# A change to a kernel

A Trainium2 kernel in Tile for eight cores. Each change is traced through the code before it is run; then its result is given, and at the end why.

## The inputs

From the reference program:

~~~python
D_MODEL = 2048
BATCH = 1
SEQ = 256
DEPTH = 2
N_MIXERS = 2
N_S5 = (DEPTH + 1) // 2
N_CONV = DEPTH // 2
S5_GROUP = 16
S5_GROUPS = D_MODEL // S5_GROUP
S5_STATE = 64
S5_CHUNK = 128
DT_MIN = 1e-3
DT_MAX = 1e-1
CONV_WIDTH = 31
D_FF = ((8 * D_MODEL + 3 * 256 - 1) // (3 * 256)) * 256
ALPHA = (2 * DEPTH) ** 0.25
BETA = (8 * DEPTH) ** -0.25
LN_EPS = 1e-5
N_MOD = 6
kernel_name = 'hybrid_s5_conformer_conv_deepnorm_adaln'
_drawn_inputs = setup_float32
def setup_float32(seed: int = 0) -> dict:
    key = jax.random.key(0)
    ks = jax.random.split(key, 24)
    f32 = jnp.float32
    D, G, P, I, F, W = D_MODEL, S5_GROUPS, S5_STATE, S5_GROUP, D_FF, CONV_WIDTH
    nrm = lambda k, shape, s: jax.random.normal(k, shape, f32) * s
    n_idx = jnp.arange(P, dtype=f32)
    return {
        'x': nrm(ks[0], (BATCH, SEQ, D), 1.0),
        'c': nrm(ks[1], (BATCH, D), 1.0),
        'ada_w': nrm(ks[2], (DEPTH, D, N_MOD * D), 0.1 * D ** -0.5),
        'ada_b': nrm(ks[3], (DEPTH, N_MOD * D), 0.01),
        'ln_g': 1.0 + nrm(ks[4], (DEPTH, 2, D), 0.01),
        'ln_b': nrm(ks[5], (DEPTH, 2, D), 0.01),
        's5_lam_re': -0.5 + nrm(ks[6], (N_S5, G, P), 0.01),
        's5_lam_im': math.pi * n_idx + nrm(ks[7], (N_S5, G, P), 0.01),
        's5_log_dt': jax.random.uniform(ks[8], (N_S5, G), f32, math.log(DT_MIN), math.log(DT_MAX)),
        's5_b_re': nrm(ks[9], (N_S5, G, P, I), (2 * I) ** -0.5),
        's5_b_im': nrm(ks[10], (N_S5, G, P, I), (2 * I) ** -0.5),
        's5_c_re': nrm(ks[11], (N_S5, G, I, P), (2 * P) ** -0.5),
        's5_c_im': nrm(ks[12], (N_S5, G, I, P), (2 * P) ** -0.5),
        's5_d': nrm(ks[13], (N_S5, D), 1.0),
        's5_w_glu': nrm(ks[14], (N_S5, D, 2 * D), BETA * D ** -0.5),
        'cv_w_pw1': nrm(ks[15], (N_CONV, D, 2 * D), D ** -0.5),
        'cv_w_dw': nrm(ks[16], (N_CONV, W, D), W ** -0.5),
        'cv_b_dw': nrm(ks[17], (N_CONV, D), 0.01),
        'cv_norm_g': 1.0 + nrm(ks[18], (N_CONV, D), 0.01),
        'cv_norm_b': nrm(ks[19], (N_CONV, D), 0.01),
        'cv_w_pw2': nrm(ks[20], (N_CONV, D, D), BETA * D ** -0.5),
        'ffn_w_gu': nrm(ks[21], (DEPTH, D, 2 * F), D ** -0.5),
        'ffn_w_down': nrm(ks[22], (DEPTH, F, D), BETA * F ** -0.5),
    }
def setup_float32(seed=0):
    import zlib
    import numpy as np
    out = dict(_drawn_inputs(seed))
    spreads = {}
    factors = {'ada_b': 6.92,
     'ln_g': 2.769,
     'ln_b': 2.701,
     's5_lam_re': 64.0,
     's5_lam_im': 64.0,
     's5_log_dt': 64.0,
     's5_b_re': 64.0,
     's5_b_im': 64.0,
     's5_c_re': 64.0,
     's5_c_im': 64.0,
     'cv_b_dw': 8.0,
     'cv_norm_g': 64.0,
     'cv_norm_b': 64.0}
    for name, (base, spread) in spreads.items():
        noise = np.random.default_rng([zlib.crc32(name.encode()), seed]).standard_normal(out[name].shape)
        drawn = base * np.exp(spread * noise) if base else spread * noise
        out[name] = __import__('jax').numpy.asarray(drawn.astype(out[name].dtype))
    for name, factor in factors.items():
        out[name] = (out[name] * factor).astype(out[name].dtype)
    return out
def setup_inputs():
    return {k: jnp.asarray(v).astype(jnp.bfloat16) for k, v in setup_float32(0).items()}
~~~

## The kernel

This version passes the check below. Parts that the changes do not touch are left out, as marked.

~~~python
import math
from concourse import bass, mybir
BF = mybir.dt.bfloat16
F32 = mybir.dt.float32
I32 = mybir.dt.int32
I16 = mybir.dt.int16
ALU = mybir.AluOpType
ACTF = mybir.ActivationFunctionType
AX = mybir.AxisListType
GROUPS = [list(range(8))]
CORES = ("core_a", "core_b", "hbm")
D = 2048
SEQ = 256
FF = 5632
FL = FF // 8
W = 31
ALPHA = 4 ** 0.25
EPS = 1e-5
T8 = 8
NC_ = 32
def input_shard_spec():
    return {
# ... lines 23 to 37 left out
    }
def kernel(tc, ins, outs):
    from contextlib import ExitStack
    with ExitStack() as es:
        es.enter_context(tc.manual_schedule(engines={mybir.EngineType.PE, mybir.EngineType.Pool, mybir.EngineType.DVE, mybir.EngineType.Activation}))
        _kernel(tc, ins, outs, es)
def _kernel(tc, ins, outs, es):
    nc = tc.nc
    V, S, G, PE, SP = nc.vector, nc.scalar, nc.gpsimd, nc.tensor, nc.sync
# ... lines 47 to 49 left out
    wpool = es.enter_context(tc.sbuf_pool(name="wts", bufs=1))
    psum = es.enter_context(tc.psum_pool(name="ps", bufs=1))
    def ct(shape, dt, name):
        return cpool.tile(shape, dt, name=name, tag=name)
    def st(shape, dt, tag, bufs=2):
        return spool.tile(shape, dt, name=tag, tag=tag, bufs=bufs)
    def mmps(shape=(128, 512), dt=F32):
        return psum.tile(list(shape), dt, name="mm", tag="mm", bufs=6)
    def auxps(shape=(128, 512), dt=F32):
        return psum.tile(list(shape), dt, name="aux", tag="aux", bufs=2)
    crow = ct([16, 128], BF, "crow")
    SP.dma_start(out=crow[:], in_=ins["c"][0].rearrange("(k p) -> k p", p=128))
    braw = ct([128, 2, 8, 16], BF, "braw")
    pid = SP.partition_id()
    identf = ct([128, 128], F32, "identf")
    G.memset(identf[:], 0.0)
    G.affine_select(out=identf[:], in_=identf[:], compare_op=ALU.not_equal, fill=1.0, base=0, pattern=[[-1, 128]], channel_multiplier=1)
    ident = ct([128, 128], BF, "ident")
    vrow = ct([128, 128], BF, "vrow")
    V.memset(vrow[:], 0.0)
    V.tensor_copy(ident[:], identf[:])
    NK = 41
    kvi = ct([128, NK], F32, "kvi")
    G.iota(kvi[:, 0:9], [[1, 9]], base=0, channel_multiplier=0, allow_small_or_imprecise_dtypes=True)
    G.iota(kvi[:, 9:41], [[8, 32]], base=0, channel_multiplier=0, allow_small_or_imprecise_dtypes=True)
    onesf = ct([128, 128], F32, "onesf")
    V.memset(onesf[:], 1.0)
    invd = ct([128, 1], F32, "invd")
    V.memset(invd[:], 1.0 / D)
    mhalf = ct([128, 1], F32, "mhalf")
    V.memset(mhalf[:], -0.5)
    ZC = st([128, 2, 2, 8, 8, 2, 16], BF, "big16", 1)
    Zp, CW = ZC[:, 0], ZC[:, 1]
    Cp = ct([128, 2, 8, 2, 16], BF, "Cp")
    V.memset(Cp[:], 0.0)
# ... lines 85 to 87 left out
    AHEAD = 700 * 1024
    gate = [None]
    def wload(out, in_):
        d = SP.dma_start(out=out, in_=in_)
        size = 2 * math.prod(out.shape)
        ahead = 0
        if gate[0] is not None:
            tc.add_manual_dep(d.ins, gate[0].ins.name, sync_dep, reason="exchange first")
            gate[0] = None
        for prev, n in reversed(hist):
            if ahead >= AHEAD:
                tc.add_manual_dep(d.ins, prev.ins.name, sync_dep, reason="dma queue depth")
                break
            ahead += n
        hist.append((d, size))
        return d
    dtrow = ct([8, 2], BF, "dtrow")
    S.dma_start(out=dtrow[:], in_=ins["s5_log_dt"][0].rearrange("(a e) -> a e", e=2))
    lamrow = ct([8, 2, 128], BF, "lamrow")
    S.dma_start(out=lamrow[:, 0, :], in_=ins["s5_lam_re"][0].rearrange("(a e) p -> a (e p)", e=2))
    S.dma_start(out=lamrow[:, 1, :], in_=ins["s5_lam_im"][0].rearrange("(a e) p -> a (e p)", e=2))
    craw = ct([128, 2, 2, 2, 64], BF, "craw")
    for ri, nm in enumerate(("s5_c_re", "s5_c_im")):
# ... lines 111 to 114 left out
    OFF = {}
    o = 24
    for nm, n in (("s5_d", 2), ("ln_g", 8), ("ln_b", 8), ("cv_b_dw", 2), ("cv_w_dw", 62), ("cv_norm_g", 2), ("cv_norm_b", 2)):
        OFF[nm] = o
        o += n
    def load_vrow():
        own = bass.ds(pid * 256, 256)
        SP.dma_start(out=vrow[0:24, :], in_=ins["ada_b"].rearrange("l (m n) -> (l m) n", m=6)[:, own].rearrange("a (j n) -> a j n", n=128))
        G.dma_start(out=vrow[24:26, :], in_=ins["s5_d"].rearrange("l (j n) -> (l j) n", n=128))
        for nm in ("ln_g", "ln_b"):
            SP.dma_start(out=vrow[OFF[nm] : OFF[nm] + 8, :], in_=ins[nm].rearrange("l t n -> (l t) n")[:, own].rearrange("a (j n) -> a j n", n=128))
        G.dma_start(out=vrow[OFF["cv_b_dw"] : OFF["cv_b_dw"] + 2, :], in_=ins["cv_b_dw"].rearrange("l (j n) -> (l j) n", n=128))
        G.dma_start(out=vrow[OFF["cv_w_dw"] : OFF["cv_w_dw"] + 62, :], in_=ins["cv_w_dw"].rearrange("l t (j n) -> (l t j) n", n=128))
    def slot():
        return wpool.tile([128, 3072], BF, name="w", tag="w", bufs=12)
    def mslot():
        return wpool.tile([128, 2048], BF, name="m", tag="m", bufs=MSLOTS)
    MSLOTS = 9
    def load_mat(src):
        ts = []
        src = src.rearrange("(k p) n -> p k n", p=128)
        for q in range(2):
            t = mslot()[:].rearrange("p (k n) -> p k n", k=8)
            for e in range(2):
                wload(t[:, 4 * e : 4 * e + 4], src[:, 8 * q + 4 * e : 8 * q + 4 * e + 4, :])
            ts.append(t)
        return lambda k, c: ts[k // 8][:, k % 8, 128 * c : 128 * c + 128]
    def load_ada(l, m):
        return load_mat(ins["ada_w"][l, :, bass.ds(pid * 256 + m * 2048, 256)])
    def load_cols(w, off):
        return load_mat(w[:, bass.ds(pid * 256 + off, 256)])
    def load_gu(l):
        ts = [slot()[:, 0:2816].rearrange("p (k n) -> p k n", k=2) for _ in range(8)]
        for parts in (((0, 0, 384), (1, 0, 448)), ((0, 384, 704), (1, 448, 704))):
            for q, t in enumerate(ts):
                for gv, a, b in parts:
                    src = ins["ffn_w_gu"][l, 256 * q : 256 * q + 256, bass.ds(pid * FL + gv * FF + a, b - a)]
                    wload(t[:, :, gv * FL + a : gv * FL + b], src.rearrange("(k p) n -> p k n", p=128))
        return ts
    def load_down(l):
        ts = []
        for q in range(4):
            t = slot()
            w = ins["ffn_w_down"][l, :, 512 * q : 512 * q + 512]
            for a, b in ((0, 3), (3, 5)):
                wload(t[:, 512 * a : 512 * b].rearrange("p (k n) -> p k n", k=b - a), w[64 + 128 * a : 64 + 128 * b].rearrange("(k p) n -> p k n", p=128))
            G.memset(t[0:64, 2560:3072], 0.0)
            wload(t[64:128, 2560:3072], w[0:64, :])
            ts.append(t)
        return ts
    SP.dma_start(out=braw[:, 0], in_=ins["s5_b_re"][0].rearrange("(a e) p i -> (e p) a i", e=2))
    SP.dma_start(out=braw[:, 1], in_=ins["s5_b_im"][0].rearrange("(a e) p i -> (e p) a i", e=2))
    w_sc = load_ada(0, 1)
    load_vrow()
    for nm in ("cv_norm_g", "cv_norm_b"):
# ... lines 170 to 189 left out
    V.tensor_tensor(out=lrt[:], in0=lam[:], in1=dt[:].unsqueeze(1).broadcast_to([128, 2, 8]), op=ALU.mult)
    bK = [128, NK, 8]
    tA, tB_, tC = (slot()[:].bitcast(F32) for _ in range(3))
    v3 = lambda t, i: t[:, 328 * i : 328 * i + 328].rearrange("p (k a) -> p k a", a=8)
    angr, Emag, ang, nr = (v3(tA, i) for i in range(4))
    sn, cs = v3(tB_, 0), v3(tB_, 1)
    MAGIC = 12582912.0
    CW1 = 6.28125
    CW2 = 2 * math.pi - CW1
    PI_ = 3.1415925
# ... lines 200 to 203 left out
        V.tensor_tensor(out=ang[:, k], in0=lrt[:, 1, :].unsqueeze(1).broadcast_to(sh_), in1=kb, op=ALU.mult)
        yield
        V.tensor_scalar(out=nr[:, k], in0=ang[:, k], scalar1=1.0 / (2 * math.pi), scalar2=MAGIC, op0=ALU.mult, op1=ALU.add)
        yield
        V.tensor_scalar(out=nr[:, k], in0=nr[:, k], scalar1=MAGIC, scalar2=None, op0=ALU.subtract)
        yield
        V.scalar_tensor_tensor(out=ang[:, k], in0=nr[:, k], scalar=-CW1, in1=ang[:, k], op0=ALU.mult, op1=ALU.add)
        yield
        V.scalar_tensor_tensor(out=ang[:, k], in0=nr[:, k], scalar=-CW2, in1=ang[:, k], op0=ALU.mult, op1=ALU.add)
        yield
        V.tensor_scalar(out=ang[:, k], in0=ang[:, k], scalar1=PI_, scalar2=-PI_, op0=ALU.min, op1=ALU.max)
    def tables_b(a, b):
        k = slice(a, b)
        S.activation(cs[:, k], ang[:, k], ACTF.Sin, scale=0.5)
        S.activation(sn[:, k], ang[:, k], ACTF.Sin)
        S.activation(cs[:, k], cs[:, k], ACTF.Square)
        V.tensor_scalar(out=cs[:, k], in0=cs[:, k], scalar1=-2.0, scalar2=1.0, op0=ALU.mult, op1=ALU.add)
    V.tensor_tensor(out=angr, in0=lrt[:, 0, :].unsqueeze(1).broadcast_to(bK), in1=kvi[:].unsqueeze(2).broadcast_to(bK), op=ALU.mult)
# ... lines 222 to 225 left out
    V.tensor_tensor(out=den[:], in0=lam[:], in1=lam[:], op=ALU.mult)
    next(ta)
    rden = ct([128, 8], F32, "rden")
    V.tensor_tensor(out=rden[:], in0=den[:, 0], in1=den[:, 1], op=ALU.add)
# ... lines 230 to 233 left out
    V.tensor_tensor(out=rl[:], in0=lam[:], in1=rden[:].unsqueeze(1).broadcast_to([128, 2, 8]), op=ALU.mult)
    next(ta)
    ch = ct([128, 16], F32, "ch")
    V.tensor_scalar(out=ch[:], in0=psc[:, 0:16], scalar1=0.5, scalar2=None, op0=ALU.mult)
    next(ta, None)
    cact = ct([128, 16], BF, "cact")
    V.scalar_tensor_tensor(out=cact[:], in0=cth[:], scalar=1.0, in1=ch[:], op0=ALU.add, op1=ALU.mult)
    tables_b(0, 9)
    pw = ct([128, 2, 9, 8], F32, "pw")
    V.tensor_tensor(out=pw[:, 1], in0=Emag[:, 0:9, :], in1=sn[:, 0:9, :], op=ALU.mult)
    V.tensor_tensor(out=pw[:, 0], in0=Emag[:, 0:9, :], in1=cs[:, 0:9, :], op=ALU.mult)
    pwx = st([128, 2, 9, 8, 16], BF, "gz1", 1)
    G.tensor_copy(pwx[:, 1], pw[:, 1].unsqueeze(3).broadcast_to([128, 9, 8, 16]))
    Mbd = st([128, 2, 8, 128], BF, "gz0", 1)
    G.memset(Mbd[:], 0.0)
    G.memset(CW[:, 0], 0.0)
    for ri in range(2):
        S.copy(craw[:, ri, :, 1, :], craw[:, ri, :, 0, :])
    S.copy(pwx[:, 0], pw[:, 0].unsqueeze(3).broadcast_to([128, 9, 8, 16]))
    ai1 = pw[:, 1, 1, :]
    am1 = ct([128, 8], F32, "am1")
    cf = ct([128, 2, 8], F32, "cf")
    tcf = ct([128, 2, 8], F32, "tcf")
    V.tensor_tensor(out=tcf[:, 0], in0=ai1, in1=rl[:, 1], op=ALU.mult)
    V.tensor_scalar(out=am1[:], in0=pw[:, 0, 1, :], scalar1=1.0, scalar2=None, op0=ALU.subtract)
    V.tensor_tensor(out=cf[:, 1], in0=ai1, in1=rl[:, 0], op=ALU.mult)
    V.tensor_tensor(out=cf[:, 0], in0=am1[:], in1=rl[:, 0], op=ALU.mult)
    V.tensor_tensor(out=tcf[:, 1], in0=am1[:], in1=rl[:, 1], op=ALU.mult)
    V.tensor_tensor(out=cf[:, 0], in0=cf[:, 0], in1=tcf[:, 0], op=ALU.add)
    V.tensor_tensor(out=cf[:, 1], in0=cf[:, 1], in1=tcf[:, 1], op=ALU.subtract)
    sB = [128, 8, 16]
    Bb = ct([128, 2, 8, 16], BF, "Bb")
    tB = [ct(sB, F32, f"tB{i}") for i in range(4)]
    cr_ = cf[:, 0].unsqueeze(2).broadcast_to(sB)
    ci_ = cf[:, 1].unsqueeze(2).broadcast_to(sB)
    V.tensor_tensor(out=tB[0][:], in0=braw[:, 0], in1=cr_, op=ALU.mult)
    V.tensor_tensor(out=tB[2][:], in0=braw[:, 1], in1=cr_, op=ALU.mult)
    V.tensor_tensor(out=tB[1][:], in0=braw[:, 1], in1=ci_, op=ALU.mult)
    V.tensor_tensor(out=tB[3][:], in0=braw[:, 0], in1=ci_, op=ALU.mult)
    V.tensor_tensor(out=Bb[:, 0], in0=tB[0][:], in1=tB[1][:], op=ALU.subtract)
    V.tensor_tensor(out=Bb[:, 1], in0=tB[2][:], in1=tB[3][:], op=ALU.add)
    def cmul(dst, pk, x, E, ri, two, h=None):
        aa = slice(0, 8) if h is None else slice(4 * h, 4 * h + 4)
        sZ = [128, 8, aa.stop - aa.start, 16]
        pbc = lambda q: pwx[:, q, pk : pk + 8, aa]
        xbc = lambda q: x[:, q, aa].unsqueeze(1).broadcast_to(sZ)
        E.tensor_tensor(out=two[:, 0, :, aa], in0=pbc(0), in1=xbc(ri), op=ALU.mult)
        E.tensor_tensor(out=two[:, 1, :, aa], in0=pbc(1), in1=xbc(1 - ri), op=ALU.mult)
        for e in range(2):
            pp = slice(64 * e, 64 * e + 64)
            f = lambda t: t.rearrange("p k a i -> p (k a) i") if h is None else t
            E.tensor_tensor(out=f(dst[pp, ri, :, aa, e]), in0=f(two[pp, 0, :, aa]), in1=f(two[pp, 1, :, aa]), op=ALU.subtract if ri == 0 else ALU.add)
    Cc = ct([128, 2, 8, 16], BF, "Cc")
    ps = auxps((128, 2, 2, 128), BF)
    for ri in range(2):
        for h in range(2):
            PE.transpose(ps[:, ri, h, :], craw[:, ri, h].rearrange("p d q -> p (d q)"), ident[:])
    for ri in range(2):
        for e in range(2):
            pp = slice(64 * e, 64 * e + 64)
            src = ps[pp, ri].rearrange("p h (a e o) -> p (h a) e o", a=4, e=2)[:, :, e, :]
            S.copy(Cc[pp, ri], src)
            S.mul(Cp[pp, ri, :, e], src, 1.0 - 2.0 * ri)
    ps = auxps()
    PE.matmul(ps[:, 0:128], lhsT=vrow[:], rhs=ident[:], start=True, stop=True)
    vec = ct([128, 128], F32, "vec")
    S.copy(vec[:], ps[:, 0:128])
    def vcol(nm, idx=0):
        return vec[:, OFF[nm] + 2 * idx : OFF[nm] + 2 * idx + 2]
    mods = [ct([128, 6, 2], F32, f"mod{l}") for l in range(2)]
    def gemv_mm(w):
        ps = auxps()
        for j in range(2):
            for k in range(16):
                PE.matmul(ps[:, j : j + 1], lhsT=w(k, j), rhs=cact[:, k : k + 1], start=(k == 0), stop=(k == 15))
        return ps
    def gemv_add(l, m, ps):
        V.tensor_tensor(out=mods[l][:, m, :], in0=ps[:, 0:2], in1=vec[:, 12 * l + 2 * m : 12 * l + 2 * m + 2], op=ALU.add)
        return mods[l][:, m, :]
    def gemv(l, m, w):
        return gemv_add(l, m, gemv_mm(w))
    def plus1(t, name, scale=1.0):
        r = ct([128, 2], F32, name)
        V.tensor_scalar(out=r[:], in0=t, scalar1=1.0, scalar2=scale, op0=ALU.add, op1=ALU.mult)
        return r
    def gb(l, which, sc1, sh, name):
        g = ct([128, 2], F32, name + "g")
        b = ct([128, 2], F32, name + "b")
        V.tensor_tensor(out=g[:], in0=vcol("ln_g", 2 * l + which), in1=sc1[:], op=ALU.mult)
        V.tensor_tensor(out=b[:], in0=vcol("ln_b", 2 * l + which), in1=sc1[:], op=ALU.mult)
        V.tensor_tensor(out=b[:], in0=b[:], in1=sh, op=ALU.add)
        return g, b
    env = {}
    H = 128
    FM = 264
    class Exchange:
        def __init__(self, tiles):
            self.t = tiles
            self.inc = {}
            self.cm = tc.collective(replica_groups=GROUPS, shared_outs=[t[:] for t in tiles], sems=len(tiles))
            self.cc = self.cm.__enter__()
        def trigger(self, i, in_, pattern="R p f -> S p R f"):
            kw = {"repeat": pattern} if pattern.startswith("R p f") else {"rearrange": pattern}
            self.inc[i] = self.cc.remote_dma_broadcast_einops(self.t[i][:], in_, remote_sem=self.cc.sems[i], **kw)
        def wait(self, i):
            self.cc.wait_inc(self.cc.sems[i], self.inc[i], acquire=[self.t[i][:]])
        def send(self, i, in_):
            self.trigger(i, in_)
            self.wait(i)
        def close(self):
            self.cm.__exit__(None, None, None)
    def square_of(z):
        sq = st([128, 2, H], F32, "sq")
        S.activation(sq[:], z, ACTF.Square)
        return sq
    def stats_mm(z, sq, dst):
        ps = auxps()
        for q, t in enumerate((z, sq[:])):
            for j in range(2):
                PE.matmul(ps[:, q : q + 1], lhsT=t[:, j, :], rhs=invd[:], start=(j == 0), stop=(j == 1))
        V.tensor_copy(dst, ps[:, 0:2])
    def token_stats(all_f32):
        mq = st([128, 2], F32, "smq")
        env["arrived"] = V.tensor_reduce(out=mq[:], in_=all_f32.rearrange("p r f -> p f r"), axis=AX.X, op=ALU.add)
        w = st([128, 1], F32, "nw")
        y = st([128, 1], F32, "ny")
        nm = st([128, 1], F32, "snm")
        V.scalar_tensor_tensor(out=w[:], in0=mq[:, 0:1], scalar=mq[:, 0:1], in1=mq[:, 1:2], op0=ALU.mult, op1=ALU.subtract)
        V.tensor_scalar(out=w[:], in0=w[:], scalar1=-1.0, scalar2=0.0, op0=ALU.mult, op1=ALU.max)
        V.tensor_scalar(out=w[:], in0=w[:], scalar1=EPS, scalar2=None, op0=ALU.add)
        G.tensor_tensor(out=y[:], in0=w[:], in1=mhalf[:], op=ALU.pow)
        V.scalar_tensor_tensor(out=nm[:], in0=mq[:, 0:1], scalar=-1.0, in1=y[:], op0=ALU.mult, op1=ALU.mult)
        return y, nm
    def spread(y, nm, dt_=F32):
        dg = st([128, 2, H], F32, "dg")
        V.tensor_scalar(out=dg[:, 0, :], in0=identf[:], scalar1=y[:], scalar2=None, op0=ALU.mult)
        V.tensor_scalar(out=dg[:, 1, :], in0=identf[:], scalar1=nm[:], scalar2=None, op0=ALU.mult)
        ps = auxps()
        PE.matmul(ps[:, 0:256], lhsT=onesf[:], rhs=dg[:].rearrange("p a t -> p (a t)"), start=True, stop=True)
        ab = st([128, 2, H], dt_, "ab" if dt_ == F32 else "abb", 2)
        S.copy(ab[:], ps[:, 0:256].rearrange("p (a t) -> p a t", a=2))
        return ab
    def new_msg(gp, bp, hf):
        msg = st([128, FM], I16, "msg")
        if hf == 0:
            m = msg[:, 0:260].bitcast(BF).rearrange("p (j n) -> p j n", j=2)
            V.tensor_copy(m[:, :, 128], gp[:])
            V.tensor_copy(m[:, :, 129], bp[:])
        else:
            V.memset(msg[:, 0:260].rearrange("p (j n) -> p j n", j=2)[:, :, 128:130], 0)
        return msg
    def fill_msg(msg, z, gp):
        for j in range(2):
            V.tensor_scalar(out=msg[:, 130 * j : 130 * j + 128].bitcast(BF), in0=z[:, j, :], scalar1=gp[:, j : j + 1], scalar2=None, op0=ALU.mult)
    def mstat(t):
        return t[..., 260:264].bitcast(F32)
    def zk(zall, hf, k):
        r, j = divmod(k, 2)
        n = 130 if hf == 0 else 128
        return zall[:, r, 130 * j : 130 * j + n].bitcast(BF)
    def ztiles():
        return [st([128, 8, FM], I16, f"gz{h}", 1) for h in range(2)]
    def ytiles():
        return [st([128, 8, 256], BF, f"gy{h}", 1) for h in range(2)]
    def alpha_gb(l, which, name):
        g = ct([128, 2], F32, name + "ga")
        b = ct([128, 2], F32, name + "ba")
        V.tensor_scalar(out=g[:], in0=vcol("ln_g", 2 * l + which), scalar1=ALPHA, scalar2=None, op0=ALU.mult)
        V.tensor_scalar(out=b[:], in0=vcol("ln_b", 2 * l + which), scalar1=ALPHA, scalar2=None, op0=ALU.mult)
        return g, b
    def ln_own(z, ab, g, b):
        sh_ = [128, 2, H]
        t = st(sh_, F32, "lnt")
        ax = st(sh_, F32, "ax")
        V.tensor_tensor(out=t[:], in0=z[:], in1=ab[:, 0, :].unsqueeze(1).broadcast_to(sh_), op=ALU.mult)
        V.tensor_tensor(out=t[:], in0=t[:], in1=ab[:, 1, :].unsqueeze(1).broadcast_to(sh_), op=ALU.add)
        for j in range(2):
            S.activation(ax[:, j, :], t[:, j, :], ACTF.Identity, scale=g[:, j : j + 1], bias=b[:, j : j + 1])
        return ax
    def fold2(ps, ab, ex):
        sh_ = [128, 2, H]
        t = st(sh_, F32, "ft", 3)
        V.tensor_tensor(out=t[:], in0=ps[:, :, 0:128], in1=ab[:, 0, :].unsqueeze(1).broadcast_to(sh_), op=ALU.mult)
        for q in range(2):
            V.scalar_tensor_tensor(out=t[:, q, :], in0=ab[:, 1, :], scalar=ex[:, q, 0:1], in1=t[:, q, :], op0=ALU.mult, op1=ALU.add)
        return t
    def exb(l, n):
        return ct([128, n, 2, 2], F32, l)
    def pair_ps(w=130):
        return mmps()[:, 0 : 2 * w].rearrange("p (q n) -> p q n", q=2)
    def ffn(l, gu, dn, zall, sts, z_in, out_stage, late, side=lambda: None, mid=None):
        ga, ba = alpha_gb(l, 0, f"f{l}")
        ex = exb(f"fex{l}", 6)
        abs_, hids = [], []
        for hf in range(2):
# ... lines 429 to 435 left out
            def gu_tile(i):
                p = pair_ps()
                if i < 5:
                    for gv in range(2):
                        c0 = gv * (FL + 64) + 128 * i
                        for k in range(16):
                            PE.matmul(p[:, gv, 0:n], lhsT=gu[k // 2][:, k % 2, c0 : c0 + 128], rhs=zk(zall[hf], hf, k), start=(k == 0), stop=(k == 15))
                else:
                    for k in range(16):
                        PE.matmul(p[:, 0, 0:n], lhsT=gu[k // 2][:, k % 2, 640:768], rhs=zk(zall[hf], hf, k), start=(k == 0), stop=(k == 15))
                return p
# ... lines 447 to 471 left out
            for i in range(1, 6):
                epi(i, gu_tile(i))
                if hf == 0 and i == 2:
                    late()
                side()
        pin, out = ytiles(), ztiles()
        X = Exchange(pin + out)
        def down(hf):
            pout = st([128, 8, 2, H], BF, "pout", 2)
            for q in range(4):
                p = mmps()
                for a in range(4):
                    for k in range(6):
                        PE.matmul(p[:, 128 * a : 128 * a + 128], lhsT=dn[q][:, 512 * k + 128 * a : 512 * k + 128 * a + 128], rhs=hids[hf][:, k, :], start=(k == 0), stop=(k == 5))
                dst = pout[:, 2 * q : 2 * q + 2].rearrange("p r j t -> p (r j t)")
                if q % 2 == 0:
                    V.tensor_copy(dst, p[:])
                else:
                    S.copy(dst, p[:])
            X.trigger(hf, pout[:].rearrange("p r j t -> p r (j t)"), "R p S f -> S p R f")
        down(0)
        axs = [ln_own(z_in[hf], abs_[hf], ga, ba) for hf in range(2)]
        down(1)
        X.wait(0)
        zs = [out_stage(0, X, out, pin[0], axs[0])]
        X.wait(1)
        zs.append(out_stage(1, X, out, pin[1], axs[1]))
        X.wait(2)
        s0 = token_stats(mstat(out[0]))
        X.trigger(3, zs[1][1][:])
        zs = [z[0] for z in zs]
        def rest():
            X.wait(3)
            X.close()
            return token_stats(mstat(out[1]))
        if mid is None:
            return out, [s0], zs, rest
        mid(0, out[0], s0)
        mid(1, out[1], rest())
    def collect(pin, ax, gtf1):
        p = mmps()
        for r in range(8):
            PE.matmul(p[:, 0:256], lhsT=ident[:], rhs=pin[:, r, :], start=(r == 0), stop=(r == 7))
        z = st([128, 2, H], F32, "z", 3)
        for j in range(2):
            V.scalar_tensor_tensor(out=z[:, j, :], in0=p[:, 128 * j : 128 * j + 128], scalar=gtf1[:, j : j + 1], in1=ax[:, j, :], op0=ALU.mult, op1=ALU.add)
        return z
    rho = ct([128, 8, NC_], F32, "rho")
    S.copy(rho[:], Emag[:, 8, :].unsqueeze(2).broadcast_to([128, 8, NC_]))
    G.memset(rho[:, :, 0:1], 0.0)
    cwt = [slot()[:, 0:2048].rearrange("p (q k a i) -> p q k a i", q=2, k=8, a=8) for _ in range(2)]
    cmul(CW, 1, Cc, G, 1, cwt[1])
    G.memset(vpad[:], 0.0)
    ps = auxps((128, 2, 256), BF)
    for j in range(2):
        for tb in range(2):
            PE.transpose(ps[:, j, 128 * tb : 128 * tb + 128], xtok[:, tb, 128 * j : 128 * j + 128], ident[:])
    xT = ct([128, 2, 256], BF, "xT")
    S.copy(xT[:], ps[:])
    u32 = ct([128, 2, 256], F32, "u32")
    ub = ct([128, 2, 256], BF, "ub")
    WinT = [st([128, 2, 8, 128], BF, "pout", 2) for _ in range(2)]
    wps = []
    def win_t(ri):
        for h in range(2):
            ps = mmps((128, 8, 128), BF)
            for k in range(8):
                PE.transpose(ps[:, k, :], Zp[:, ri, k, 4 * h : 4 * h + 4].rearrange("p a e i -> p (a e i)"), ident[:])
            wps.append(ps)
    cmul(Zp, 0, Bb, V, 0, st([128, 2, 8, 8, 16], BF, "gy0", 1))
    psc_ = gemv_mm(w_sc)
    win_t(0)
    psh_ = gemv_mm(w_sh)
    for h in range(2):
        S.copy(WinT[h][:, 0], wps[h][:])
    cmul(Zp, 0, Bb, V, 1, st([128, 2, 8, 8, 16], BF, "gy1", 1))
    sc1 = plus1(gemv_add(0, 1, psc_), "sc1_0")
    sh = gemv_add(0, 0, psh_)
    for j in range(2):
        V.tensor_scalar(out=ub[:, j, :], in0=xT[:, j, :], scalar1=sc1[:, j : j + 1], scalar2=sh[:, j : j + 1], op0=ALU.mult, op1=ALU.add)
# ... lines 552 to 554 left out
    for _ in tables_a(9, 41):
# ... lines 556 to 567 left out
        dst = Ssb.rearrange("p r (h g) c -> p g h r c", g=4)[:, g4]
# ... lines 569 to 578 left out
    for gp in range(8):
        h, g4 = divmod(gp, 4)
        for k in range(8):
            for ri in range(2):
                PE.matmul(
                    psMv[32 * g4 : 32 * g4 + 32, h, k, :],
                    lhsT=Zp[:, ri, k, gp].rearrange("p e i -> p (e i)"),
# ... lines 586 to 588 left out
    for g4 in range(4):
        pp = slice(32 * g4, 32 * g4 + 32)
        S.copy(Mbd[pp, :, :, 32 * g4 : 32 * g4 + 32].rearrange("p h k o -> p (h k) o"),
               psMv[pp].rearrange("p h k o -> p (h k) o"))
    cosT = cs[:, 9:41, :].rearrange("p c a -> p a c")
    sinT = sn[:, 9:41, :].rearrange("p c a -> p a c")
    sR = [128, 8, NC_]
    rr = [tC[:, 256 * i : 256 * i + 256].rearrange("p (a c) -> p a c", a=8) for i in range(4)]
    r1, r2, r3, r4 = rr
    G.tensor_tensor(out=r2, in0=Ssb[:, 1], in1=sinT, op=ALU.mult)
    V.tensor_tensor(out=r1, in0=Ssb[:, 0], in1=cosT, op=ALU.mult)
    V.tensor_tensor(out=r3, in0=Ssb[:, 1], in1=cosT, op=ALU.mult)
    V.tensor_tensor(out=r4, in0=Ssb[:, 0], in1=sinT, op=ALU.mult)
    V.tensor_tensor(out=r3, in0=r3, in1=r4, op=ALU.subtract)
    V.tensor_tensor(out=r1, in0=r1, in1=r2, op=ALU.add)
    Gs = tC[:, 1024:1536].rearrange("p (r a c) -> p r a c", r=2, a=8)
    fl = lambda t: t.rearrange("p a c -> p (a c)")
    V.tensor_tensor_scan(out=fl(Gs[:, 1]), data0=fl(rho[:]), data1=fl(r3), initial=0.0, op0=ALU.mult, op1=ALU.add)
    V.tensor_tensor_scan(out=fl(Gs[:, 0]), data0=fl(rho[:]), data1=fl(r1), initial=0.0, op0=ALU.mult, op1=ALU.add)
    q1, q2, q3, q4 = rr
    G.tensor_tensor(out=q2, in0=Gs[:, 1], in1=sinT, op=ALU.mult)
    V.tensor_tensor(out=q3, in0=Gs[:, 1], in1=cosT, op=ALU.mult)
    V.tensor_tensor(out=q1, in0=Gs[:, 0], in1=cosT, op=ALU.mult)
    V.tensor_tensor(out=q4, in0=Gs[:, 0], in1=sinT, op=ALU.mult)
    Hb = ct([128, 2, 8, NC_], BF, "Hb")
    V.tensor_tensor(out=Hb[:, 0], in0=q1, in1=q2, op=ALU.subtract)
    V.scalar_tensor_tensor(out=Hb[:, 1], in0=q3, scalar=-1.0, in1=q4, op0=ALU.mult, op1=ALU.subtract)
    for h in range(2):
        cmul(CW, 1, Cc, V, 0, cwt[0], h)
    psg_ = gemv_mm(w_gt)
    psf_ = gemv_mm(load_ada(0, 4))
    glu_v = load_cols(ins["s5_w_glu"][0], 0)
    glu_g = load_cols(ins["s5_w_glu"][0], 2048)
    w_shf = load_ada(0, 3)
    yt = ytiles()
    X = Exchange(yt)
    ysend = ct([128, 2, 256], BF, "ysend")
    pys = []
    for h in range(2):
        py = mmps()
        pyv = py[:, 0:256].rearrange("p (c s) -> p c s", s=T8)
        pys.append((py, pyv))
        for k in range(T8):
            PE.matmul(pyv[:, :, k:T8], lhsT=Mbd[:, h, k, :], rhs=ubv[:, h, :, 0 : T8 - k], start=(k == 0), stop=False, skip_group_check=True)
    for ri, h in ((1, 0), (1, 1), (0, 0), (0, 1)):
        py, pyv = pys[h]
# ... lines 635 to 644 left out
        py, pyv = pys[h]
        y = st([128, 256], F32, "ft", 3)
        V.scalar_tensor_tensor(out=y[:], in0=u32[:, h, :], scalar=vcol("s5_d")[:, h : h + 1], in1=py[:, 0:256], op0=ALU.mult, op1=ALU.add)
# ... lines 648 to 655 left out
    g1, b1 = gb(0, 0, plus1(sc, "sc1_0f"), sh, "gb0f")
    glu = [[pair_ps(128) for j in range(2)] for hf in range(2)]
    def glu_mm(hf, j, jj, first, last):
        for q, w in enumerate((glu_v, glu_g)):
            for r in range(8):
                PE.matmul(glu[hf][j][:, q, :], lhsT=w(2 * r + jj, j), rhs=yt[jj][:, r, 128 * hf : 128 * hf + 128], start=(first and r == 0 and q == 0), stop=(last and r == 7), skip_group_check=True)
    zall = ztiles()
    zs, msgs, sqs = [], [], []
    def glu_epi(hf):
        z = st([128, 2, H], F32, "z", 3)
        for j in range(2):
            p = glu[hf][j]
            th = st([128, H], F32, "th")
            S.activation(th[:], p[:, 1, :], ACTF.Tanh, scale=0.5)
            V.scalar_tensor_tensor(out=th[:], in0=th[:], scalar=1.0, in1=p[:, 0, :], op0=ALU.add, op1=ALU.mult)
            V.scalar_tensor_tensor(out=z[:, j, :], in0=th[:], scalar=hg[:, j : j + 1], in1=ax0[:, j, 128 * hf : 128 * hf + 128], op0=ALU.mult, op1=ALU.add)
        zs.append(z)
    def pre_send(hf, z, gp, bp):
        sq = square_of(z[:])
        msg = new_msg(gp, bp, hf)
        fill_msg(msg, z, gp)
        stats_mm(z[:], sq, mstat(msg[:]))
        return msg
    X = Exchange(zall)
# ... lines 680 to 692 left out
    sts = [token_stats(mstat(zall[0]))]
    X.trigger(1, msg[:])
    def late():
        X.wait(1)
        X.close()
        sts.append(token_stats(mstat(zall[1])))
    def mod_filler(l, m, name):
        def f():
            env[name] = gemv(l, m, load_ada(l, m))
        return f
    diag = st([128, 2, W, 128], BF, "big16", 1)
    todo = [(j, t) for j in range(2) for t in range(W)]
    def diag_some():
# ... lines 706 to 713 left out
        if n == 6:
            env["gt1"] = plus1(gemv(0, 5, w_gtf), "gt1_0f")
        elif n == 7:
            env["sc"] = gemv(1, 1, w11)
        elif n == 8:
            sh = gemv(1, 0, w10)
            env["gb"] = gb(0, 1, plus1(env["sc"], "sc1_1"), sh, "gb1m")
        elif n == 9:
            env["gt"] = gemv(1, 2, w12)
        elif n == 10:
            env["scf"] = gemv(1, 4, w14)
    def out0(hf, X, out, pin, ax):
        g1, b1 = env["gb"]
        z = collect(pin, ax, env["gt1"])
        msg = pre_send(hf, z, g1, b1)
        if hf == 0:
            X.trigger(2, msg[:])
        return z, msg
    gu0, dn0 = load_gu(0), load_down(0)
    w_gtf = load_ada(0, 5)
    w11, w10, w12, w14 = (load_ada(1, m) for m in (1, 0, 2, 4))
    pw1 = [load_cols(ins["cv_w_pw1"][0], 0), load_cols(ins["cv_w_pw1"][0], 2048)]
    zall, sts, zs, rest = ffn(0, gu0, dn0, zall, sts, zs, out0, late, diag_some)
    assert not todo
    gt, scf = env["gt"], env["scf"]
    gate[0] = env["arrived"]
    w_shf = load_ada(1, 3)
    pw2 = load_mat(ins["cv_w_pw2"][0])
    gu1 = load_gu(1)
    gt1 = plus1(gt, "gt1_1")
    ex = exb("pex", 2)
    hb = ct([128, 2], F32, "hb")
    abs_ = []
    def pw1_mm(hf, j):
        n = 130 if hf == 0 else 128
        p = pair_ps()
        for q in range(2):
            for k in range(16):
                PE.matmul(p[:, q, 0:n], lhsT=pw1[q](k, j), rhs=zk(zall[hf], hf, k), start=(k == 0), stop=(k == 15))
        return p
    def pw1_epi(hf, j, p):
        ab = abs_[hf]
        if hf == 0:
            V.tensor_copy(ex[:, j], p[:, :, 128:130])
            V.tensor_scalar(out=hb[:, j : j + 1], in0=ex[:, j, 1, 1:2], scalar1=0.5, scalar2=None, op0=ALU.mult)
        t = fold2(p, ab, ex[:, j])
        th = st([128, H], F32, "th")
        S.activation(th[:], t[:, 1, :], ACTF.Tanh, scale=0.5, bias=hb[:, j : j + 1])
        V.tensor_scalar(out=th[:], in0=th[:], scalar1=0.5, scalar2=0.5, op0=ALU.mult, op1=ALU.add)
        o = W - 1 + 128 * hf
        V.scalar_tensor_tensor(out=vpad[:, j, o : o + 128], in0=t[:, 0, :], scalar=ex[:, j, 0, 1:2], in1=th[:], op0=ALU.add, op1=ALU.mult)
    pp0 = pw1_mm(0, 0)
    abs_.append(spread(*sts[0]))
    pw1_epi(0, 0, pp0)
    pw1_epi(0, 1, pw1_mm(0, 1))
    sts.append(rest())
    pp0 = pw1_mm(1, 0)
    abs_.append(spread(*sts[1]))
    pw1_epi(1, 0, pp0)
    pw1_epi(1, 1, pw1_mm(1, 1))
    xa = alpha_gb(0, 1, "x2")
    w_gtf = load_ada(1, 5)
    dn1 = load_down(1)
    ct_ = [st([128, 8, 2], F32, f"cst{h}", 1) for h in range(2)]
    cvt = ytiles()
    zall = ztiles()
    X = Exchange(ct_ + cvt + zall)
    def conv_mm(hf, j):
        pc = mmps()
        for t in range(W):
            PE.matmul(pc[:, 0:128], lhsT=diag[:, j, t, :], rhs=vpad[:, j, 128 * hf + t : 128 * hf + t + 128], start=(t == 0), stop=(t == W - 1))
        return pc
    def conv_epi(cv, sq, j, pc):
        b = vcol("cv_b_dw")[:, j : j + 1]
        S.activation(sq[:, j, :], pc[:, 0:128], ACTF.Square, bias=b)
        V.tensor_scalar(out=cv[:, j, :], in0=pc[:, 0:128], scalar1=b, scalar2=None, op0=ALU.add)
    cvs, sqs = [], []
    for hf in range(2):
        cvs.append(st([128, 2, H], F32, "cv"))
        sqs.append(st([128, 2, H], F32, "sq"))
    def conv_stats(hf):
        m = st([128, 2], F32, "smsg")
        stats_mm(cvs[hf][:], sqs[hf], m[:])
        X.trigger(hf, m[:])
    for j in range(2):
        conv_epi(cvs[0], sqs[0], j, conv_mm(0, j))
    pc = conv_mm(1, 0)
    conv_stats(0)
    conv_epi(cvs[1], sqs[1], 0, pc)
    conv_epi(cvs[1], sqs[1], 1, conv_mm(1, 1))
    shf = gemv(1, 3, w_shf)
    g1, b1 = gb(1, 0, plus1(scf, "sc1_1f"), shf, "gb1f")
    conv_stats(1)
    axs = [ln_own(zs[hf], abs_[hf], *xa) for hf in range(2)]
    def norm(hf):
        X.wait(hf)
        ab = spread(*token_stats(ct_[hf][:]))
        sh_ = [128, 2, H]
        cv = cvs[hf]
        V.tensor_tensor(out=cv[:], in0=cv[:], in1=ab[:, 0, :].unsqueeze(1).broadcast_to(sh_), op=ALU.mult)
        V.tensor_tensor(out=cv[:], in0=cv[:], in1=ab[:, 1, :].unsqueeze(1).broadcast_to(sh_), op=ALU.add)
        m = st([128, 2, H], BF, "cvm")
        for j in range(2):
            S.activation(m[:, j, :], cv[:, j, :], ACTF.Silu, scale=vcol("cv_norm_g")[:, j : j + 1], bias=vcol("cv_norm_b")[:, j : j + 1])
        X.trigger(2 + hf, m[:].rearrange("p j t -> p (j t)"))
    norm(0)
    gtf = gemv(1, 5, w_gtf)
    norm(1)
    zs = []
    def res(hf):
        X.wait(2 + hf)
        p = [mmps(), mmps()]
        for j in range(2):
            for k in range(16):
                PE.matmul(p[j][:, 0:128], lhsT=pw2(k, j), rhs=cvt[hf][:, k // 2, 128 * (k % 2) : 128 * (k % 2) + 128], start=(k == 0), stop=(k == 15))
        z = st([128, 2, H], F32, "z", 3)
        for j in range(2):
            V.scalar_tensor_tensor(out=z[:, j, :], in0=p[j][:, 0:128], scalar=gt1[:, j : j + 1], in1=axs[hf][:, j, :], op0=ALU.mult, op1=ALU.add)
        zs.append(z)
        msg = pre_send(hf, z, g1, b1)
        X.trigger(4 + hf, msg[:])
    res(0)
    res(1)
    X.wait(4)
    sts = [token_stats(mstat(zall[0]))]
    def late():
        X.wait(5)
        X.close()
        sts.append(token_stats(mstat(zall[1])))
    gt1 = plus1(gtf, "gt1_1f")
    gbo = st([128, 2, 2048], BF, "big16", 1)
    for i, nm_ in enumerate(("ln_g", "ln_b")):
        S.dma_start(out=gbo[:, i, :], in_=ins[nm_][1, 1:2, :].broadcast_to([128, 2048]))
    def out1(hf, X, out, pin, ax):
        z = collect(pin, ax, gt1)
        sq = square_of(z[:])
        zb = st([128, 2, H], BF, "zb")
        V.tensor_copy(zb[:], z[:])
        msg = st([128, FM], I16, "msg")
        V.memset(msg[:, 256:260], 0)
        ps = auxps((128, 256), BF)
        for j in range(2):
            PE.transpose(ps[:, 128 * j : 128 * j + 128], zb[:, j, :], ident[:])
        V.tensor_copy(msg[:, 0:256].bitcast(BF), ps[:])
        stats_mm(z[:], sq, mstat(msg[:]))
        if hf == 0:
            X.trigger(2, msg[:])
        return z, msg
    def fin(hf, t, ss):
        y, nm = ss
        ot = st([128, 8, 256], BF, "pout", 2)
        for c in range(4):
            rr = slice(2 * c, 2 * c + 2)
            S.activation(ot[:, rr], t[:, rr, 0:256].bitcast(BF), ACTF.Identity, scale=y[:], bias=nm[:])
            gv = lambda i: gbo[:, i, 512 * c : 512 * c + 512].rearrange("p (r n) -> p r n", n=256)
            V.tensor_tensor(out=ot[:, rr], in0=ot[:, rr], in1=gv(0), op=ALU.mult)
            V.tensor_tensor(out=ot[:, rr], in0=ot[:, rr], in1=gv(1), op=ALU.add)
            if c % 2 == 1:
                rr = slice(2 * c - 2, 2 * c + 2)
                SP.dma_start(out=outs[0][0, 128 * hf : 128 * hf + 128, 512 * c - 512 : 512 * c + 512].rearrange("p (r n) -> p r n", n=256), in_=ot[:, rr])
    ffn(1, gu1, dn1, zall, sts, zs, out1, late, mid=fin)
~~~

## The check

Each version is built for the chip and then run in the instruction-level simulator with its race detector on. The run must end, and the outputs must be finite and agree with the reference within bounds. A version can fail by a data race, a semaphore race, a deadlock, NaN or inf, wrong values, a read of memory that it has not written, or a refusal by the build. The simulator fills memory that was never written with NaN and refuses most reads of bytes that still belong to an earlier tile. Tile gives a tile its slot at its first write; tiles of one tag take their slots in the order in which the code first writes them, while other ready work may be reordered; a deadlock over slots is found when the kernel is built.

## Change 1, to the kernel above

~~~diff
--- before.py
+++ after.py
@@ -74,8 +74,9 @@
     G.iota(kvi[:, 9:41], [[8, 32]], base=0, channel_multiplier=0, allow_small_or_imprecise_dtypes=True)
     onesf = ct([128, 128], F32, "onesf")
     V.memset(onesf[:], 1.0)
-    invd = ct([128, 1], F32, "invd")
-    V.memset(invd[:], 1.0 / D)
+    invd = ct([128, 2], F32, "invd")
+    V.memset(invd[:, 0:1], 1.0 / D)
+    V.memset(invd[:, 1:2], -1.0 / D)
     mhalf = ct([128, 1], F32, "mhalf")
     V.memset(mhalf[:], -0.5)
     ZC = st([128, 2, 2, 8, 8, 2, 16], BF, "big16", 1)
@@ -325,7 +326,7 @@
         return g, b
     env = {}
     H = 128
-    FM = 264
+    FM = 266
     class Exchange:
         def __init__(self, tiles):
             self.t = tiles
@@ -348,29 +349,26 @@
         return sq
     def stats_mm(z, sq, dst):
         ps = auxps()
-        for q, t in enumerate((z, sq[:])):
+        for q, n, t in ((0, 2, z), (2, 1, sq[:])):
             for j in range(2):
-                PE.matmul(ps[:, q : q + 1], lhsT=t[:, j, :], rhs=invd[:], start=(j == 0), stop=(j == 1))
-        V.tensor_copy(dst, ps[:, 0:2])
+                PE.matmul(ps[:, q : q + n], lhsT=t[:, j, :], rhs=invd[:, 0:n], start=(j == 0), stop=(j == 1))
+        V.tensor_copy(dst, ps[:, 0:3])
     def token_stats(all_f32):
-        mq = st([128, 2], F32, "smq")
+        mq = st([128, 3], F32, "smq", 4)
         env["arrived"] = V.tensor_reduce(out=mq[:], in_=all_f32.rearrange("p r f -> p f r"), axis=AX.X, op=ALU.add)
         w = st([128, 1], F32, "nw")
-        y = st([128, 1], F32, "ny")
-        nm = st([128, 1], F32, "snm")
-        V.scalar_tensor_tensor(out=w[:], in0=mq[:, 0:1], scalar=mq[:, 0:1], in1=mq[:, 1:2], op0=ALU.mult, op1=ALU.subtract)
-        V.tensor_scalar(out=w[:], in0=w[:], scalar1=-1.0, scalar2=0.0, op0=ALU.mult, op1=ALU.max)
-        V.tensor_scalar(out=w[:], in0=w[:], scalar1=EPS, scalar2=None, op0=ALU.add)
+        y = st([128, 1], F32, "ny", 4)
+        V.scalar_tensor_tensor(out=w[:], in0=mq[:, 0:1], scalar=mq[:, 1:2], in1=mq[:, 2:3], op0=ALU.mult, op1=ALU.add)
+        V.tensor_scalar(out=w[:], in0=w[:], scalar1=0.0, scalar2=EPS, op0=ALU.max, op1=ALU.add)
         G.tensor_tensor(out=y[:], in0=w[:], in1=mhalf[:], op=ALU.pow)
-        V.scalar_tensor_tensor(out=nm[:], in0=mq[:, 0:1], scalar=-1.0, in1=y[:], op0=ALU.mult, op1=ALU.mult)
-        return y, nm
-    def spread(y, nm, dt_=F32):
+        return y[:], mq[:, 1:2]
+    def spread(y, neg, dt_=F32):
         dg = st([128, 2, H], F32, "dg")
-        V.tensor_scalar(out=dg[:, 0, :], in0=identf[:], scalar1=y[:], scalar2=None, op0=ALU.mult)
-        V.tensor_scalar(out=dg[:, 1, :], in0=identf[:], scalar1=nm[:], scalar2=None, op0=ALU.mult)
+        V.tensor_scalar(out=dg[:, 0, :], in0=identf[:], scalar1=y, scalar2=None, op0=ALU.mult)
+        V.tensor_scalar(out=dg[:, 1, :], in0=identf[:], scalar1=y, scalar2=neg, op0=ALU.mult, op1=ALU.mult)
         ps = auxps()
         PE.matmul(ps[:, 0:256], lhsT=onesf[:], rhs=dg[:].rearrange("p a t -> p (a t)"), start=True, stop=True)
-        ab = st([128, 2, H], dt_, "ab" if dt_ == F32 else "abb", 2)
+        ab = st([128, 2, H], dt_, "ab" if dt_ == F32 else "abb", 3)
         S.copy(ab[:], ps[:, 0:256].rearrange("p (a t) -> p a t", a=2))
         return ab
     def new_msg(gp, bp, hf):
@@ -386,7 +384,7 @@
         for j in range(2):
             V.tensor_scalar(out=msg[:, 130 * j : 130 * j + 128].bitcast(BF), in0=z[:, j, :], scalar1=gp[:, j : j + 1], scalar2=None, op0=ALU.mult)
     def mstat(t):
-        return t[..., 260:264].bitcast(F32)
+        return t[..., 260:266].bitcast(F32)
     def zk(zall, hf, k):
         r, j = divmod(k, 2)
         n = 130 if hf == 0 else 128
@@ -496,9 +494,9 @@
         zs = [out_stage(0, X, out, pin[0], axs[0])]
         X.wait(1)
         zs.append(out_stage(1, X, out, pin[1], axs[1]))
+        X.trigger(3, zs[1][1][:])
         X.wait(2)
         s0 = token_stats(mstat(out[0]))
-        X.trigger(3, zs[1][1][:])
         zs = [z[0] for z in zs]
         def rest():
             X.wait(3)
@@ -736,9 +734,9 @@
     zall, sts, zs, rest = ffn(0, gu0, dn0, zall, sts, zs, out0, late, diag_some)
     assert not todo
     gt, scf = env["gt"], env["scf"]
-    gate[0] = env["arrived"]
     w_shf = load_ada(1, 3)
     pw2 = load_mat(ins["cv_w_pw2"][0])
+    gate[0] = env["arrived"]
     gu1 = load_gu(1)
     gt1 = plus1(gt, "gt1_1")
     ex = exb("pex", 2)
@@ -762,19 +760,13 @@
         V.tensor_scalar(out=th[:], in0=th[:], scalar1=0.5, scalar2=0.5, op0=ALU.mult, op1=ALU.add)
         o = W - 1 + 128 * hf
         V.scalar_tensor_tensor(out=vpad[:, j, o : o + 128], in0=t[:, 0, :], scalar=ex[:, j, 0, 1:2], in1=th[:], op0=ALU.add, op1=ALU.mult)
-    pp0 = pw1_mm(0, 0)
+    pp = pw1_mm(0, 0)
     abs_.append(spread(*sts[0]))
-    pw1_epi(0, 0, pp0)
+    pw1_epi(0, 0, pp)
     pw1_epi(0, 1, pw1_mm(0, 1))
     sts.append(rest())
-    pp0 = pw1_mm(1, 0)
-    abs_.append(spread(*sts[1]))
-    pw1_epi(1, 0, pp0)
-    pw1_epi(1, 1, pw1_mm(1, 1))
     xa = alpha_gb(0, 1, "x2")
-    w_gtf = load_ada(1, 5)
-    dn1 = load_down(1)
-    ct_ = [st([128, 8, 2], F32, f"cst{h}", 1) for h in range(2)]
+    ct_ = [st([128, 8, 3], F32, f"cst{h}", 1) for h in range(2)]
     cvt = ytiles()
     zall = ztiles()
     X = Exchange(ct_ + cvt + zall)
@@ -792,19 +784,9 @@
         cvs.append(st([128, 2, H], F32, "cv"))
         sqs.append(st([128, 2, H], F32, "sq"))
     def conv_stats(hf):
-        m = st([128, 2], F32, "smsg")
+        m = st([128, 3], F32, "smsg")
         stats_mm(cvs[hf][:], sqs[hf], m[:])
         X.trigger(hf, m[:])
-    for j in range(2):
-        conv_epi(cvs[0], sqs[0], j, conv_mm(0, j))
-    pc = conv_mm(1, 0)
-    conv_stats(0)
-    conv_epi(cvs[1], sqs[1], 0, pc)
-    conv_epi(cvs[1], sqs[1], 1, conv_mm(1, 1))
-    shf = gemv(1, 3, w_shf)
-    g1, b1 = gb(1, 0, plus1(scf, "sc1_1f"), shf, "gb1f")
-    conv_stats(1)
-    axs = [ln_own(zs[hf], abs_[hf], *xa) for hf in range(2)]
     def norm(hf):
         X.wait(hf)
         ab = spread(*token_stats(ct_[hf][:]))
@@ -816,8 +798,25 @@
         for j in range(2):
             S.activation(m[:, j, :], cv[:, j, :], ACTF.Silu, scale=vcol("cv_norm_g")[:, j : j + 1], bias=vcol("cv_norm_b")[:, j : j + 1])
         X.trigger(2 + hf, m[:].rearrange("p j t -> p (j t)"))
+    pp = pw1_mm(1, 0)
+    pc = conv_mm(0, 0)
+    abs_.append(spread(*sts[1]))
+    pw1_epi(1, 0, pp)
+    conv_epi(cvs[0], sqs[0], 0, pc)
+    pc = conv_mm(0, 1)
+    pp = pw1_mm(1, 1)
+    w_gtf = load_ada(1, 5)
+    dn1 = load_down(1)
+    conv_epi(cvs[0], sqs[0], 1, pc)
+    conv_stats(0)
+    pw1_epi(1, 1, pp)
+    shf = gemv(1, 3, w_shf)
+    g1, b1 = gb(1, 0, plus1(scf, "sc1_1f"), shf, "gb1f")
+    conv_epi(cvs[1], sqs[1], 0, conv_mm(1, 0))
     norm(0)
-    gtf = gemv(1, 5, w_gtf)
+    conv_epi(cvs[1], sqs[1], 1, conv_mm(1, 1))
+    conv_stats(1)
+    axs = [ln_own(zs[hf], abs_[hf], *xa) for hf in range(2)]
     norm(1)
     zs = []
     def res(hf):
@@ -840,15 +839,19 @@
         X.wait(5)
         X.close()
         sts.append(token_stats(mstat(zall[1])))
-    gt1 = plus1(gtf, "gt1_1f")
+    def gtf_late():
+        n = env["side1"] = env.get("side1", 0) + 1
+        if n == 10:
+            env["gt1b"] = plus1(gemv(1, 5, w_gtf), "gt1_1f")
     gbo = st([128, 2, 2048], BF, "big16", 1)
     for i, nm_ in enumerate(("ln_g", "ln_b")):
         S.dma_start(out=gbo[:, i, :], in_=ins[nm_][1, 1:2, :].broadcast_to([128, 2048]))
     def out1(hf, X, out, pin, ax):
-        z = collect(pin, ax, gt1)
+        z = collect(pin, ax, env["gt1b"])
         sq = square_of(z[:])
         zb = st([128, 2, H], BF, "zb")
-        V.tensor_copy(zb[:], z[:])
+        for j in range(2):
+            V.tensor_scalar(out=zb[:, j, :], in0=z[:, j, :], scalar1=vcol("ln_g", 3)[:, j : j + 1], scalar2=None, op0=ALU.mult)
         msg = st([128, FM], I16, "msg")
         V.memset(msg[:, 256:260], 0)
         ps = auxps((128, 256), BF)
@@ -860,15 +863,24 @@
             X.trigger(2, msg[:])
         return z, msg
     def fin(hf, t, ss):
-        y, nm = ss
+        y, neg = ss
         ot = st([128, 8, 256], BF, "pout", 2)
+        pf = [mmps((128, 2, 256)) for _ in range(4)]
+        row = lambda i, c: gbo[:, i, 512 * c : 512 * c + 512].rearrange("p (r n) -> p r n", n=256)
+        dm = st([128, 128], BF, "dm")
+        S.mul(dm[:], ident[:], neg)
+        for c in range(4):
+            PE.matmul(pf[c][:], lhsT=ident[:], rhs=t[:, 2 * c : 2 * c + 2, 0:256].bitcast(BF), start=True, stop=False)
+        for c in range(4):
+            PE.matmul(pf[c][:], lhsT=dm[:], rhs=row(0, c), start=False, stop=True)
         for c in range(4):
             rr = slice(2 * c, 2 * c + 2)
-            S.activation(ot[:, rr], t[:, rr, 0:256].bitcast(BF), ACTF.Identity, scale=y[:], bias=nm[:])
-            gv = lambda i: gbo[:, i, 512 * c : 512 * c + 512].rearrange("p (r n) -> p r n", n=256)
-            V.tensor_tensor(out=ot[:, rr], in0=ot[:, rr], in1=gv(0), op=ALU.mult)
-            V.tensor_tensor(out=ot[:, rr], in0=ot[:, rr], in1=gv(1), op=ALU.add)
-            if c % 2 == 1:
+            if c % 2 == 0:
+                S.activation(ot[:, rr], pf[c][:], ACTF.Copy, scale=y)
+            else:
+                V.scalar_tensor_tensor(out=ot[:, rr], in0=pf[c][:], scalar=y, in1=row(1, c), op0=ALU.mult, op1=ALU.add)
+                r0 = slice(2 * c - 2, 2 * c)
+                V.tensor_tensor(out=ot[:, r0], in0=ot[:, r0], in1=row(1, c - 1), op=ALU.add)
                 rr = slice(2 * c - 2, 2 * c + 2)
-                SP.dma_start(out=outs[0][0, 128 * hf : 128 * hf + 128, 512 * c - 512 : 512 * c + 512].rearrange("p (r n) -> p r n", n=256), in_=ot[:, rr])
-    ffn(1, gu1, dn1, zall, sts, zs, out1, late, mid=fin)
+                (S if hf == 1 and c == 3 else SP).dma_start(out=outs[0][0, 128 * hf : 128 * hf + 128, 512 * c - 512 : 512 * c + 512].rearrange("p (r n) -> p r n", n=256), in_=ot[:, rr])
+    ffn(1, gu1, dn1, zall, sts, zs, out1, late, gtf_late, mid=fin)
~~~

### Trace

1. Hunks in order.
 - `invd` becomes [128, 2], with 1/D and -1/D.
 - `FM` goes 264 to 266 (tags "msg", "gz0", "gz1").
 - `stats_mm` writes three PSUM columns. `token_stats` reads three, returns APs, and has "smq" and "ny" at 4 buffers. `spread` takes `neg`, and "ab" has 3 buffers.
 - `mstat` covers 260:266.
 - `X.trigger(3, ...)` moves above `X.wait(2)`.
 - `gate[0]` is set two loads later.
 - The second-half pw1 calls move below `ct_`, `cvt`, `zall = ztiles()` and `X = Exchange(...)`. `ct_` and `smsg` grow to 3 floats.
 - The conv, norm and load calls are reordered.
 - The last gate's gemv goes into `gtf_late`.
 - `out1` scales by ln_g. `fin` uses four "mm" banks, a "dm" tile and an ACT-queue store.

2. Statistics layout. `mstat` starts at element 260, byte 520, a multiple of 4. A row of 266 int16 is 532 bytes, also a multiple of 4, so every r is aligned for fp32. Six int16 give three fp32, matching `dst` in `V.tensor_copy(dst, ps[:, 0:3])`. For a msg tile, `new_msg` fills 0:260 and this copy fills 260:266; in `out1` it is 0:256, the memset 256:260, then the copy. All 266 elements are written before a trigger.

3. PSUM accumulation in `stats_mm`. Trip (0, 2, z): j=0 with start clears the bank's bits and writes columns 0 and 1; j=1 accumulates. Trip (2, 1, sq): j=0 starts again, clearing bits but not data, and writes column 2; j=1 accumulates. The Trainium skill's PSUM page says that `first_mm` clears bits, not data, so the closed group in columns 0 and 1 survives. `invd[:, 0:2]` is written by the two memsets.

4. Arithmetic. `mq` holds m, -m, E. The first op gives m*(-m)+E, the variance; then max 0 and + EPS; pow with -0.5 gives y. `spread` builds identf*y and identf*y*(-m), the same two rows as before. `neg` stays a view of `mq`, which outlives `token_stats`; four "smq" buffers cover the two halves live together. The numbers agree.

5. Early trigger 3. Does it send an unfinished msg? `zs[1][1]` is the msg returned by `out_stage(1, ...)`, whose last write is the statistics copy, traced before the trigger. Semaphore 3 is its own, and `rest()` still waits on it before reading `out[1]`. "msg" has two buffers, one for trigger 2 and one for trigger 3. Nothing new is unordered here.

6. Gate. `gate[0] = env["arrived"]` now precedes `load_gu(1)`, so its first `wload` takes the edge. At that point "arrived" is the reduce of `s0`, already traced. No cycle follows, since that reduce needs none of the loads of `load_gu(1)`.

7. The moved pw1 calls. Which tile does `pw1_mm(1, 0)` read? Its body is unchanged: `rhs=zk(zall[hf], hf, k)`. `zall` is not a parameter; it is a free variable of `_kernel`, looked up when the call runs.
 - `pw1_mm(0, 0)` and `pw1_mm(0, 1)` run while `zall` is the pair returned by `ffn(0, ...)`, filled through exchanges 2 and 3.
 - After `sts.append(rest())` come `cvt = ytiles()` and `zall = ztiles()`. From there `zall` names two new tiles of tags "gz0" and "gz1".
 - `pp = pw1_mm(1, 0)` now runs after that line. With hf=1, k=0 the operand is `zall[1][:, 0, 0:128]`; k=7 gives r=3, columns 130:258; k=15 gives r=7, columns 130:258. All of these lie in the new "gz1" tile. `pw1_mm(1, 1)` reads the same tile.

8. Who writes the new "gz1" before those reads? `X = Exchange(ct_ + cvt + zall)` puts two `ct_`, two `cvt`, two `zall` at indices 0 to 5, so `zall[1]` is index 5. Its only writer is `X.trigger(4 + hf, msg[:])` with hf=1 in `res(1)`, and its wait is `X.wait(5)` in `late()`. Both come long after pw1. Moreover `res(1)` needs `X.wait(3)`, fed by `norm(1)`, which follows `pw1_epi(1, 1, pp)`. So in PE's code order the read precedes every write to that tile, on every schedule.

9. Could the bytes still be the desired old ones? `ztiles()` uses one buffer per tag, so the new tile takes the old address, where layer 0's z was received. Those bytes may physically hold the wanted values, but they belong to the earlier tile. The check refuses most reads of bytes still belonging to an earlier tile; with no data from any writer under the new name, the access is invalid either way. In the former order all four pw1 calls ran before the rebind, so this is new.

10. Remaining places. `conv_mm(0, 0)` reads `vpad` columns up to 157, written by the first-half epilogues. `conv_mm(1, 0)` follows `pw1_epi(1, 0, pp)`, and `conv_mm(1, 1)` follows `pw1_epi(1, 1, pp)`. `norm` is defined before its first call; its `ct_` of [128, 8, 3] matches `smsg` of three floats.

11. `gtf_late`: the printed loop calls `side()` five times per half, so the tenth call is in the second half at i=5 at the latest, before `down(0)` and `out1`. `env["gt1b"]` exists by then. Part of ffn is left out, but an extra side call would only make it earlier.

12. `fin`. `pf[c]` is [128, 2, 256] fp32, 2 KiB, one bank each; each bank gets one start and one accumulating matmul. `dm` is diag(-m), so the bank holds z*g - m*g; times y plus the ln_b row is the layer norm. The DVE op has one PSUM input. Two calls need eight "mm" tiles over six slots; tiles 7 and 8 reuse slots drained earlier, so no cycle. The `r0` add follows the ACT copy by a tracked dependency.

13. Weighing. Statistics, trigger order and `fin` hold up. The one certain fault is step 7: `pw1_mm(1, 0)` reads the rebound `zall[1]`, whose first write is in `res(1)`. It is met on every schedule, in the first second-half pw1 matmul. The forecast is a refused read of a tile not yet written, over an earlier tile's bytes.

Verdict before the run: it reads memory that it has not written, or goes out of bounds (chance of passing: 6 in 100).

### Result

The version read memory that it had not written, or went out of bounds.

~~~text
concourse.bass_interp.WorkerFailure: Worker process crashed during simulation: 3 (exit code 1), 5 (exit code 1), 7 (exit code 1)
Worker 3 raised RuntimeError: Attempt to read data for sbuf tensor gz1_2490 (id: 208) accessed memory that's potentially conflicting with
- gz1_2036 (line 55, id: 161)
(The other workers' errors are in this exception's `raised`, and on stderr.)
~~~

## Trying a fix

Steps 7 to 9 found this fault. In worker 3's message, `gz1_2490` (id 208) is the rebound `zall[1]` and `gz1_2036` (id 161) the earlier gz1 tile. Creating the new tiles and their `Exchange` after `pw1_mm(1, 1)` restores both reads' operand and keeps the interleaving.

~~~diff
--- before.py
+++ after.py
@@ -767,8 +767,4 @@
     sts.append(rest())
     xa = alpha_gb(0, 1, "x2")
-    ct_ = [st([128, 8, 3], F32, f"cst{h}", 1) for h in range(2)]
-    cvt = ytiles()
-    zall = ztiles()
-    X = Exchange(ct_ + cvt + zall)
     def conv_mm(hf, j):
         pc = mmps()
@@ -806,4 +802,8 @@
     pc = conv_mm(0, 1)
     pp = pw1_mm(1, 1)
+    ct_ = [st([128, 8, 3], F32, f"cst{h}", 1) for h in range(2)]
+    cvt = ytiles()
+    zall = ztiles()
+    X = Exchange(ct_ + cvt + zall)
     w_gtf = load_ada(1, 5)
     dn1 = load_down(1)
~~~

All four pw1 calls now see the pair that `ffn(0, ...)` returned. The first use of the new exchange, `conv_stats(0)`, still follows its creation, and `norm` looks up `X` only when called. Tile sizes and buffer counts stay the same, so no new space is needed, and a new slot cycle is unlikely. The remaining risk is a second fault in the reordered convolution, `gtf_late` or `fin`, which the early crash could have hidden. Chance of passing: 86 in 100.

The patched version passed the check.

The run confirms that the build accepts the moved lines and that the whole patched version passes; it was not run on a chip, and no hunk was tested alone. The patch cures the fault: the second-half matmuls again name layer 0's received tile. It gives up opening the exchange ahead of those two calls, while the interleaving with the convolution stays. The printed code shows no other place to mend.

## Why change 1 failed

The rule that decides the case is the check's: most reads of bytes that still belong to an earlier tile are refused, this matmul's among them. `zall` inside `pw1_mm` means whatever the name holds at the call. The first kernel made all four calls before `zall = ztiles()`, and that order alone protected them.

Chip harm is unclear. Peers' `res(1)` pushes need this core's `norm(1)` output, so they cannot overwrite the old bytes before these reads. But `X.wait(3)` holds no engine: it makes this core's later reads and writes of `out[1]` wait for the arrival. Whether a matmul that names the new tile waits for it too is not shown here. Not run.

The trace in hindsight. The forecast was right, by the true cause. Step 7 decided it: `zall` is "looked up when the call runs". Steps 8 and 9 followed the missing writer and the shared slot. The message bears out the conflict over the slot; the missing writer rests on the code.

Two details are false. Step 2 says "`new_msg` fills 0:260"; it writes only 128:130 and 258:260, and `fill_msg` writes 0:128 and 130:258. Step 10 says "`vpad` columns up to 157, written by the first-half epilogues". With o = W - 1 = 30 those epilogues write columns 30 to 157; columns 0 to 29 come from `G.memset(vpad[:], 0.0)`. Both conclusions stand.

Step 11 partly rests on left-out lines of `ffn` and says so. Beyond the build, the failing run settled little about `fin`, the gate or the trigger order. The patched version passed with all of them in place, though none was tested alone.

To carry over. When a call is moved below a rebinding of a name that its function reads from the enclosing scope, check which tile the name means at the new place, and who writes that tile before the first read.
